# Two-layer adaptive-norm transformer with hybrid attention, dense FFN and mixture of experts

A Trainium2 kernel in Tile, and a series of changes to it. Each change is traced through the code, then its result is given.

The kernel keeps 256 token rows in two SBUF tiles `x[0]` and `x[1]` and applies attention mixes, a dense FFN and an expert layer to them. The weights that `wload` fetches arrive by DMA from the SP queue into staging tiles, and in `wsplit` ScalarE and VectorE split a loaded tile into `hi` and `lo` parts, so that `mm3` forms a near-fp32 product from three matmuls. In `moe` the router picks experts, `moe_gather` collects up to 128 rows of one expert with a one-hot matmul, and `moe_pass` runs the experts over seven column blocks, with an overflow round inside `tc.If` when an expert has more than 128 rows. PSUM has eight banks: two slots on tag `h`, two on `pj` and four on `acc`. Tile derives all semaphores from the tiles' accesses, and a tile takes its slot at its first write and returns it when all its accessors are done.

## The inputs

The reference program's inputs, by name, type and shape:

~~~text
x: float32 [1, 256, 1024]
c: float32 [1, 1024]
ada_w: float32 [2, 1024, 6144]
ada_b: float32 [2, 6144]
mix_norm_g: float32 [2, 1024]
ffn_norm_g: float32 [2, 1024]
w_in: float32 [2, 1024, 3016]
w_out: float32 [2, 1024, 1024]
diff_lambda: float32 [2, 4, 32]
diff_norm_g: float32 [2, 64]
mla_q_norm_g: float32 [2, 256]
mla_kv_norm_g: float32 [2, 128]
mla_w_uq: float32 [2, 256, 384]
mla_w_ukv: float32 [2, 128, 512]
band_rel_bias: float32 [2, 4, 257]
ffn_w1: float32 [1, 1024, 2816]
ffn_w3: float32 [1, 1024, 2816]
ffn_w2: float32 [1, 2816, 1024]
moe_router: float32 [1, 1024, 8]
moe_w1: float32 [1, 8, 1024, 3584]
moe_w3: float32 [1, 8, 1024, 3584]
moe_w2: float32 [1, 8, 3584, 1024]
final_norm_g: float32 [1024]
ffn1_pre_g_2: float32 [1, 1024]
ffn1_w_gate_2: float32 [1, 1024, 2816]
ffn1_w_up_2: float32 [1, 1024, 2816]
ffn1_w_down_2: float32 [1, 2816, 1024]
ffn1_post_g_2: float32 [1, 1024]
mix_pre_g_2: float32 [1, 1024]
w_qkv_2: float32 [1, 1024, 3072]
na_rel_bias_2: float32 [1, 8, 15, 31]
t5_rel_bias_2: float32 [8, 32]
na_out_g_2: float32 [1, 512]
dil_out_g_2: float32 [1, 512]
w_out_2: float32 [1, 1024, 1024]
mix_post_g_2: float32 [1, 1024]
ffn2_pre_g_2: float32 [1, 1024]
ffn2_w_gate_2: float32 [1, 1024, 2816]
ffn2_w_up_2: float32 [1, 1024, 2816]
ffn2_w_down_2: float32 [1, 2816, 1024]
ffn2_post_g_2: float32 [1, 1024]
~~~

## The kernel

This version passes the check below. Parts that the changes do not touch are left out, as marked.

~~~python
import math
from contextlib import ExitStack
import concourse.bass as bass
import concourse.tile as tile
from concourse import mybir
from concourse._compat import with_exitstack
F32 = mybir.dt.float32
F32R = mybir.dt.float32r
BF16 = mybir.dt.bfloat16
I32 = mybir.dt.int32
AF = mybir.ActivationFunctionType
ALU = mybir.AluOpType
AX = mybir.AxisListType
D = 1024
T = 128
NEG = -1e30
EPS = 1e-6
D_IN = 3016
D_FF = 2816
FFE = 3584
NE = 8
ADA = 6 * D
W_IN_BLOCKS = ((1696, 2208), (2208, 2504), (1184, 1696), (768, 1184), (0, 512), (512, 768), (2504, 3016))
FF_BLOCKS = ((0, 256),) + tuple((a, a + 512) for a in range(256, D_FF, 512))
FFE_BLOCKS = tuple((a, a + 512) for a in range(0, FFE, 512))
QKV_BLOCKS = tuple((i * 512, i * 512 + 512) for i in range(6))
HALVES = ((0, 512), (512, 1024))
CST_ATT = 4 * 128 + 4 * 256 + 128 + 256
CST_LC = 512
STAGES = 4
MOE_EXTRA = 4
FFN_EXTRA = 4
CST_GEN = 128 * 5 + 128
def up_granules(blocks):
    return [(kg * 4, 4, c0, c1) for c0, c1 in blocks for kg in range(2)]
def down_granules(blocks):
    return [(c0 // 128, (c1 - c0) // 128, n0, n1) for c0, c1 in blocks for n0, n1 in HALVES]
def out_granules():
    return [(kg * 4, 4, n0, n1) for kg in range(2) for n0, n1 in HALVES]
PLANS = {
# ... lines 41 to 49 left out
OFFS = {}
for _k, _p in PLANS.items():
    _o, _l = 0, []
    for _k0, _nk, _a, _b in _p:
        _l.append(_o)
        _o += 128 * _nk * (_b - _a)
    OFFS[_k] = (_l, _o)
COLS = {}
# ... lines 58 to 63 left out
NCOLS = _n
ROW_GM0, ROW_GF0, ROW_GM1, ROW_GF1, ROW_FIN, ROW_P1, ROW_PM, ROW_P2, ROW_OG = range(9)
@with_exitstack
def kernel_body(ctx: ExitStack, tc: tile.TileContext, a: dict, out: bass.AP):
    nc = tc.nc
    PS = bass.MemoryType.PSUM
    per = ctx.enter_context(tc.tile_pool(name="per", bufs=1))
    stp = ctx.enter_context(tc.tile_pool(name="stp", bufs=STAGES))
    spl = ctx.enter_context(tc.tile_pool(name="spl", bufs=4))
    wk = ctx.enter_context(tc.tile_pool(name="wk", bufs=2))
    psum = ctx.enter_context(tc.tile_pool(name="psum", bufs=4, space=PS))
    def hps(name="hps"):
        return psum.tile([T, 512], F32, tag="h", name=name, bufs=2)
    def pps(name="pps"):
        return psum.tile([T, 512], F32, tag="pj", name=name, bufs=2)
    def aps(name="aps"):
        return psum.tile([T, 512], F32, tag="acc", name=name)
    def small(shape, dt=F32, name="sm", bufs=2):
        return wk.tile(shape, dt, tag=f"{name}{shape[1]}", name=name, bufs=bufs)
    cols = per.tile([T, NCOLS], F32, name="cols")
    nc.scalar.dma_start(cols, a["cols"])
    gen = per.tile([T, CST_GEN], F32, name="gen")
    nc.scalar.dma_start(gen, a["cst_gen"])
    x = [per.tile([T, D], F32, name=f"x{t}") for t in range(2)]
    for t in range(2):
        nc.scalar.dma_start(x[t], a["x"][t * T:(t + 1) * T, :])
    ident = gen[:, 0:128]
    ones = gen[:, 128:256]
    bones = gen[:, 256:384]
# ... lines 93 to 95 left out
    def col(name):
        s, e = COLS[name]
        return cols[:, s:e]
    extra = {"pool": None, "n": 0, "free": 0}
    def wload(key, flat, i, base=0, pool=None, tag="st"):
        k0, nk, c0, c1 = PLANS[key][i]
        w = c1 - c0
        o = base + OFFS[key][0][i]
        if pool is None:
            pool = stp
            if extra["pool"] is not None:
                extra["n"] += 1
                if extra["n"] > STAGES and extra["n"] % 2:
                    pool, tag = extra["pool"], "sx"
        st = pool.tile([T, 2048], F32, tag=tag, name=tag)
        nc.sync.dma_start(st[:, :nk * w], flat[o:o + T * nk * w].rearrange("(p f) -> p f", p=T))
        return st, nk, w
    def stages(pool):
        extra["pool"] = pool
        extra["n"] = 0
    def wsplit(ld, pool=None, pre=""):
        st, nk, w = ld
        res = []
        for k in range(0, nk, 2):
            n = min(2, nk - k)
            hi = (pool or spl).tile([T, 1024], F32R, tag=pre + "hi", name="hi")
            lo = (pool or spl).tile([T, 1024], F32R, tag=pre + "lo", name="lo")
            src = st[:, k * w:(k + n) * w]
            nc.scalar.copy(hi[:, :n * w], src)
            nc.vector.tensor_tensor(lo[:, :n * w], src, hi[:, :n * w].bitcast(F32), op=ALU.subtract)
            for j in range(n):
                res.append((hi[:, j * w:(j + 1) * w], lo[:, j * w:(j + 1) * w]))
        return res
    def mm3(ps, xh, xl, wh, wl, start, stop):
        nc.tensor.matmul(ps, xh, wh, start=start, stop=False)
        nc.tensor.matmul(ps, xh, wl, start=False, stop=False)
        nc.tensor.matmul(ps, xl, wh, start=False, stop=stop)
    def split_to(hi, lo, src):
        nc.scalar.copy(hi, src)
        nc.vector.tensor_tensor(lo, src, hi.bitcast(F32), op=ALU.subtract)
    def rsqrt(v, y, u, z, r, scale):
        nc.vector.tensor_scalar(y.bitcast(I32), v.bitcast(I32), -0.5, float(0x5F3759DF), op0=ALU.mult, op1=ALU.add)
        def residue():
            if v.shape[-1] == 1:
                nc.vector.scalar_tensor_tensor(u, y, y, v, op0=ALU.mult, op1=ALU.mult)
            else:
                nc.vector.tensor_tensor(u, y, y, op=ALU.mult)
                nc.vector.tensor_tensor(u, u, v, op=ALU.mult)
# ... lines 144 to 150 left out
    def sum_tile(k):
        return small([T, 8], name=f"rs{k}")
    def rstd(s, parts, n, scale=1.0):
        v, y, u, z, r = (s[:, i:i + 1] for i in range(2, 7))
        if parts == 2:
            nc.vector.scalar_tensor_tensor(v, s[:, 0:1], n * EPS, s[:, 1:2], op0=ALU.add, op1=ALU.add)
        else:
            nc.vector.tensor_scalar(v, s[:, 0:1], n * EPS, None, op0=ALU.add)
        rsqrt(v, y, u, z, r, scale * math.sqrt(n))
        return r
    def rms(parts, n, k, scale=1.0):
        s = sum_tile(k)
        for i, p in enumerate(parts):
            j = wk.tile([T, p.shape[-1]], BF16, tag="junk", name="junk", bufs=2, padded_shape=[T, 512])
            nc.scalar.activation(j, p, AF.Square, accum_out=s[:, i:i + 1])
        return rstd(s, len(parts), n, scale)
    def halves(v):
        return [v[:, 0:512], v[:, 512:1024]]
    def norm_y(t):
        r = rms(halves(x[t]), D, f"x{t}")
        y = wk.tile([T, D], F32, tag="y", name="y", bufs=2)
        for h in range(2):
            nc.vector.tensor_scalar(halves(y)[h], halves(x[t])[h], r, None, op0=ALU.mult)
        return y
    def hT_tiles():
        return [(wk.tile([T, 8, T], F32R, tag="hT", name="hTh", bufs=4),
                 wk.tile([T, 8, T], F32R, tag="hT", name="hTl", bufs=4)) for _ in range(2)]
    def norm_tr(t, y):
        ps = []
        for c in range(0, 8, 4):
            p = hps("trn")
            for j in range(4):
                nc.tensor.transpose(p[:, j * T:(j + 1) * T], y[:, (c + j) * T:(c + j + 1) * T], ident)
            ps.append(p)
        return ps
    def norm_ev(t, y, ps, hT, gain, shift=None):
        for c, p in zip((0, 4), ps):
            full = y[:, c * T:(c + 4) * T].rearrange("p (a b) -> p a b", a=4)
# ... lines 189 to 200 left out
            split_to(hT[t][0][:, c:c + 4, :], hT[t][1][:, c:c + 4, :], full)
    def scaled_hT(t, hT, gain):
        for h in range(2):
            p = hps("trx")
# ... lines 205 to 212 left out
    def row_rstd(t, k):
        return rms(halves(x[t]), D, f"{k}{t}")
    def norm_hT(t, hT, gain, shift=None):
        y = norm_y(t)
        norm_ev(t, y, norm_tr(t, y), hT, gain, shift)
    s_col = per.tile([T, 8], F32, name="s_col")
    nc.scalar.activation(s_col, col("c"), AF.Silu)
    s_rep = wk.tile([T, 8, T], F32, tag="hT", name="s_rep", bufs=4)
    nc.vector.tensor_copy(s_rep, s_col.unsqueeze(2).to_broadcast([T, 8, T]))
    mods = {}
    def ada(l, sec, on_pe=()):
        base = l * OFFS["ada"][1]
        if on_pe:
            acc = wk.tile([T, D], F32, tag="hT", name="adacc", bufs=4)
        else:
            acc = wk.tile([T, D], F32, tag="y", name="adacc", bufs=2)
# ... lines 229 to 252 left out
        m = per.tile([T, 8], F32, name=f"mod{l}_{sec}")
        mods[l, sec] = m
        if on_pe:
            for h in range(2):
                nc.tensor.matmul(p[h], ones, halves(acc)[h], start=False, stop=True)
            for h in range(2):
                jk = wk.tile([T, 512], BF16, tag="junk", name="adj", bufs=2)
# ... lines 260 to 275 left out
    def load_row(r):
        row = wk.tile([T, D], F32, tag="row", name="row", bufs=2)
        nc.scalar.dma_start(row, a["rows"][r:r + 1, :].to_broadcast([T, D]))
        return row
# ... lines 280 to 293 left out
        def step(kg, t):
            if kg not in ws:
                ws[kg] = [wsplit(wload("w_out", flat, kg * 2 + n, base=base)) for n in range(2)]
            if acc[t] is None:
                acc[t] = [aps(f"o{t}{n}") for n in range(2)]
            for n in range(2):
                for k in range(4):
                    kk = kg * 4 + k
                    mm3(acc[t][n], oT[t][0][:, kk, :], oT[t][1][:, kk, :], *ws[kg][n][k], kk == 0, kk == 7)
            if kg == 1:
                post(t, acc[t])
        return step
    def gated_residual(row):
        def post(t, acc):
            for n in range(2):
                xs = halves(x[t])[n]
                nc.vector.tensor_tensor(acc[n], acc[n], halves(row)[n], op=ALU.mult)
                nc.vector.tensor_tensor(xs, acc[n], xs, op=ALU.add)
        return post
    def normed_residual(row, scale=1.0):
        def post(t, acc):
            r = rms(acc, D, f"p{t}", scale)
            for n in range(2):
                xs = halves(x[t])[n]
                nc.vector.scalar_tensor_tensor(acc[n], acc[n], r, halves(row)[n], op0=ALU.mult, op1=ALU.mult)
                nc.vector.tensor_tensor(xs, acc[n], xs, op=ALU.add)
        return post
    def dense_ffn(hT, w1, w3, w2, post, hook=None, r=None):
        with ExitStack() as es:
            fp = es.enter_context(tc.tile_pool(name="ffp", bufs=2, reuse_waits="tile"))
            stages(es.enter_context(tc.tile_pool(name="ffx", bufs=FFN_EXTRA, reuse_waits="tile")))
# ... lines 325 to 327 left out
            def transposes(b, g, t):
                nw = (FF_BLOCKS[b][1] - FF_BLOCKS[b][0]) // T
                p = hps("gtr")
                for j in range(nw):
                    nc.tensor.transpose(p[:, j * T:(j + 1) * T], g[t][:, j * T:(j + 1) * T], ident)
                gh = fp.tile([T, 512], F32R, tag=f"gh{t}", name="gh")
                gl = fp.tile([T, 512], F32R, tag=f"gl{t}", name="gl")
                split_to(gh[:, :nw * T], gl[:, :nw * T], p[:, :nw * T])
                return gh, gl
            prev = None
            for b in range(nb + 1):
                gT = [None, None]
                if b < nb:
                    w = FF_BLOCKS[b][1] - FF_BLOCKS[b][0]
                    hs = []
                    for wi, flat in enumerate((w1, w3)):
# ... lines 344 to 353 left out
                        if wi == 0:
                            for t in range(2):
                                s = fp.tile([T, 512], F32, tag="s", name="s", bufs=3)
                                nc.scalar.activation(s[:, :w], p[t][:, :w], AF.Silu, scale=r[t] if r else 1.0)
                                hs.append(s)
                        else:
                            g = []
                            for t in range(2):
                                gg = fp.tile([T, 512], F32, tag="g", name="g", bufs=4)
# ... lines 363 to 403 left out
    def evac(dst, src, act=2):
        ev[0] += 1
        if ev[0] % act:
            nc.scalar.copy(dst, src)
        else:
            nc.vector.tensor_copy(dst, src)
# ... lines 410 to 421 left out
    def pv(po, pt, heads, v, nk):
        nkc = nk // T
        for i, h in enumerate(heads):
            for kc in range(nkc):
                nc.tensor.matmul(po[:, i, :], pt[:, i, kc, :], v(h, kc), start=kc == 0, stop=kc == nkc - 1)
    def per_head(v, n):
        return v.unsqueeze(2).to_broadcast([T, v.shape[-1], n])
# ... lines 429 to 439 left out
    def mix1(l, hT, hook, post):
        base = l * OFFS["w_in"][1]
        with tc.tile_pool(name="ap", bufs=1, reuse_waits="tile") as ap:
            att = ap.tile([T, CST_ATT], F32, tag="att", name="att")
            nc.scalar.dma_start(att, a["cst_att"])
            oT = [(ap.tile([T, 8, T], F32R, name=f"oTh{t}"), ap.tile([T, 8, T], F32R, name=f"oTl{t}"))
                  for t in range(2)]
            NK = (128, 256)
            def alibi(t, h):
                return att[:, h * 128:(h + 1) * 128] if t == 0 else att[:, 512 + h * 256:512 + (h + 1) * 256]
            def mask(t):
                return att[:, 1536:1664] if t == 0 else att[:, 1664:1920]
            def dba(t, h):
                return dbias[:, h * 128:(h + 1) * 128] if t == 0 else dbias[:, 512 + h * 256:512 + (h + 1) * 256]
            def nat(bi, w, tag="nat", pad=512):
                p = project(hT, "w_in", a["w_in"], bi, base=base)
                r = []
                for t in range(2):
                    n = ap.tile([T, w], F32, tag=tag, name=f"nat{bi}{t}", bufs=4 if tag == "nat" else 2,
                                padded_shape=[T, pad])
                    nc.scalar.copy(n, p[t])
                    r.append(n)
                hook(bi)
                return r
            def qT_from(srcs, scale, name):
                q = ap.tile([T, 2, 256], F32, tag="qT", name=name, bufs=2)
                for t in range(2):
                    p = hps("qtr")
                    for c in range(2):
                        nc.tensor.transpose(p[:, c * T:(c + 1) * T], srcs[t][:, c * T:(c + 1) * T], ident)
                    nc.scalar.activation(q[:, :, t * T:(t + 1) * T],
                                         p[:, :256].rearrange("p (c q) -> p c q", c=2), AF.Copy, scale=scale)
                return q
            def kbd_from(srcs, name):
                kb = ap.tile([T, 2, 2, 256], F32, tag="kbd", name=name, bufs=4)
# ... lines 475 to 483 left out
            def kbd4_from(srcs, name):
                kb = ap.tile([T, 4, 256], F32, tag="kbd", name=name, bufs=4)
                nc.gpsimd.memset(kb, 0.0)
                p = hps("ktr4")
                for t in range(2):
                    nc.tensor.transpose(p[:, t * T:(t + 1) * T], srcs[t], ident)
                for g in range(4):
                    evac(kb[g * 32:(g + 1) * 32, g, :], p[g * 32:(g + 1) * 32, :256])
                return kb
            def pair_logits(t, qT, kb):
                nk = NK[t]
                cache = {}
                def f(h):
                    hp, i = divmod(h, 2)
                    if hp not in cache:
                        p = aps("lgp")
                        nc.tensor.matmul(p[:, :2 * nk].rearrange("p (a b) -> p a b", a=2),
                                         qT[:, hp, t * T:(t + 1) * T], kb[:, hp, :, :nk], start=True, stop=True)
                        cache[hp] = p
                    return cache[hp][:, i * nk:(i + 1) * nk]
                return f
            def lgt(n=4):
                return ap.tile([T, n, 256], F32, tag="lg", name="lg", bufs=2)
            def ptt():
                return ap.tile([T, 2, 2, T], F32, tag="pT", name="pT", bufs=3)
            def onat():
                return ap.tile([T, 256], F32, tag="k1", name="onat", bufs=4)
# ... lines 511 to 521 left out
            def unit(S, P):
                S()
                if pend[0] is not None:
                    pend[0]()
                pend[0] = P
            def flush():
                pend[0]()
                pend[0] = None
            def head_unit(t, ch, logits, bias, v, pre=None):
                nk = NK[t]
                st = {}
                def S():
                    lg = lgt()
                    if pre is not None:
                        pre(lg)
                    st["lg"] = lg
                    st["rc"], _ = softmax(t, nk, range(4), logits(), bias(lg), lg)
                def P():
                    finish(t, ch, st["lg"], st["rc"], v)
                return S, P
            a1 = nat(4, 512)
            a2 = nat(5, 256, "natv", 256)
            lamv = ap.tile([T, 160], F32, tag="k1", name="lamv", bufs=4, padded_shape=[T, 256])
# ... lines 545 to 562 left out
            def a_unit(t, c):
# ... lines 564 to 568 left out
                    def alog(i):
                        k = i // per_b
                        if k not in cache:
                            p = aps("alg")
                            nc.tensor.matmul(p.rearrange("p (a b) -> p a b", a=per_b), qTa[:, c, t * T:(t + 1) * T],
                                             kba[c][:, k * per_b:(k + 1) * per_b, :nk], start=True, stop=True)
                            cache[k] = p
                        i = i % per_b
                        return cache[k][:, i * nk:(i + 1) * nk]
# ... lines 578 to 580 left out
                def P():
# ... lines 582 to 604 left out
                    for h in range(4):
                        j = wk.tile([T, 64], BF16, tag="junk", name="junk", bufs=2, padded_shape=[T, 512])
# ... lines 607 to 620 left out
            for t in range(2):
                krep = ap.tile([T, 4, 32], F32, tag="k1", name="krep", bufs=4, padded_shape=[T, 8, 32])
# ... lines 623 to 626 left out
            for t in range(2):
# ... lines 628 to 630 left out
                sc = ap.tile([T, 256], F32, tag="k1", name="sc", bufs=4)
                first = True
                for c in range(2):
                    nh = 512 // nk
                    for g0 in range(0, 4, nh):
# ... lines 636 to 638 left out
                        rl = ap.tile([T, 512], F32, tag="rl", name="rl", bufs=2)
                        nc.scalar.activation(rl, p, AF.Relu)
                        for g in range(nh):
                            h = c * 4 + g0 + g
                            nc.vector.scalar_tensor_tensor(sc[:, :nk], rl[:, g * nk:(g + 1) * nk], wi[:, h:h + 1],
                                                           mask(t) if first else sc[:, :nk],
                                                           op0=ALU.mult, op1=ALU.add)
                            first = False
                for _ in range(8):
                    m8 = small([T, 8], name="m8")
                    nc.vector.max(m8, sc[:, :nk])
                    nc.vector.match_replace(sc[:, :nk], m8, sc[:, :nk], -3.4e38)
                nc.vector.tensor_scalar(sc[:, :nk], sc[:, :nk], -3.3e38, NEG, op0=ALU.is_gt, op1=ALU.mult)
                sels.append(sc)
            b1 = nat(3, 416)
            ust = stp.tile([T, 2048], F32, tag="st", name="ust")
# ... lines 655 to 658 left out
            qTb = ap.tile([96, 4, 256], F32, tag="kbd", name="qTb", bufs=4)
            kTb = ap.tile([96, 4, 256], F32, tag="kbd", name="kTb", bufs=4)
            vb = []
            def bc(v, n):
                return v.unsqueeze(1).to_broadcast([T, n, v.shape[-1]])
            for t in range(2):
                rp = rope[:, t * 64:(t + 1) * 64]
                cosd, sind = rp[:, 0:32], rp[:, 32:64]
                qy = ap.tile([T, 384], F32, tag="bq", name="qy", bufs=4)
# ... lines 668 to 672 left out
                for c in range(3):
                    nc.tensor.transpose(p[:, c * T:(c + 1) * T], qy[:, c * T:(c + 1) * T], ident)
                qyT = ap.tile([T, 384], F32, tag="bq", name="qyT", bufs=4)
                gq = col(f"qn{l}")
                for c in range(3):
                    g = gq[:, c:c + 1] if c < 2 else col(f"kvn{l}")
                    nc.scalar.activation(qyT[:, c * T:(c + 1) * T], p[:, c * T:(c + 1) * T], AF.Copy, scale=g)
                pq = hps("uqp")
                for c in range(2):
                    nc.tensor.matmul(pq[:, :384], qyT[:, c * T:(c + 1) * T], uq[:, c, :], start=c == 0, stop=c == 1)
                pk = hps("ukp")
                nc.tensor.matmul(pk, qyT[:, 256:384], ukv, start=True, stop=True)
                qn = ap.tile([T, 4, 96], F32, tag="bq", name="qn", bufs=4)
                kn = ap.tile([T, 4, 96], F32, tag="bq", name="kn", bufs=4)
                vt = ap.tile([T, 4, 64], F32, tag="vb", name="vb", bufs=2)
# ... lines 688 to 690 left out
                nc.scalar.copy(vt, pk4[:, :, 64:128])
                vb.append(vt)
                r1 = ap.tile([T, 4, 32], F32, tag="r1", name="r1", bufs=1)
                r2 = ap.tile([T, 4, 32], F32, tag="r2", name="r2", bufs=1)
# ... lines 695 to 703 left out
                for src, dst in ((qn, qTb), (kn, kTb)):
                    p = hps("bt2")
                    for h in range(4):
                        nc.tensor.transpose(p[:96, h * T:(h + 1) * T], src[:, h, :], ident)
                    evac(dst[:, :, t * T:(t + 1) * T], p[:96, :].rearrange("p (h q) -> p h q", h=4))
            def b_logits(t):
                def make():
                    nk = NK[t]
                    cache = {}
                    def blog(h):
                        hp, i = divmod(h, 2)
                        if hp not in cache:
                            cache[hp] = aps("blg")
                        sl = cache[hp][:, i * nk:(i + 1) * nk]
                        nc.tensor.matmul(sl, qTb[:, h, t * T:(t + 1) * T], kTb[:, h, :nk], start=True, stop=True)
                        return sl
                    return blog
                return make
            for t in range(2):
                unit(*head_unit(t, 2, b_logits(t), lambda lg, t=t: (lambda h: mask(t)),
                                lambda h, kc: vb[kc][:, h, :]))
            c1 = nat(2, 512)
            qTc = qT_from([c[:, 0:256] for c in c1], 0.125, "qTc")
            kbc = kbd_from([c[:, 256:512] for c in c1], "kbc")
            def c_unit(t):
                nk = NK[t]
                def pre(lg):
                    for h in range(4):
                        nc.vector.tensor_tensor(lg[:, h, :nk], alibi(t, h), sels[t][:, :nk], op=ALU.add)
                return head_unit(t, 4, lambda: pair_logits(t, qTc, kbc), lambda lg: (lambda h: lg[:, h, :nk]),
                                 lambda h, kc: c2[kc][:, h * 64:(h + 1) * 64], pre)
            unit(*c_unit(0))
            d1 = nat(6, 512)
            qTd = qT_from([c[:, 40:296] for c in c3], 0.125, "qTd")
            kbd = kbd_from([c[:, 0:256] for c in d1], "kbdd")
            dbias = stp.tile([T, 2048], F32, tag="st", name="dbias")
            nc.sync.dma_start(dbias[:, 0:4 * 384], a["dbias"][l])
            def d_unit(t):
                return head_unit(t, 6, lambda: pair_logits(t, qTd, kbd), lambda lg: (lambda h: dba(t, h)),
                                 lambda h, kc: d1[kc][:, 256 + h * 64:256 + (h + 1) * 64])
            step = out_proj(oT, a["w_out"], l * OFFS["w_out"][1], post)
            unit(*d_unit(0))
# ... lines 746 to 749 left out
            flush()
            step(1, 0)
            step(1, 1)
    def moe_gather(mp, rnd, e, posm, yh, yl, gain, shift):
        oh = []
        ps = [hps("gat") for _ in range(2)]
        for t in range(2):
            o = mp.tile([T, T], F32R, tag=f"oh{t}", name="oh")
            pcol = posm[t][:, e:e + 1]
            if rnd:
                pc2 = small([T, 1], name="pc2")
                nc.vector.tensor_scalar(pc2, pcol, float(-T), None, op0=ALU.add)
                pcol = pc2
            nc.vector.tensor_scalar(o, iota, pcol, None, op0=ALU.is_equal)
            oh.append(o)
            for n in range(2):
                for i, src in enumerate((yh[t], yl[t])):
                    nc.tensor.matmul(ps[n], o, src[:, n * 512:(n + 1) * 512], start=t + i == 0, stop=t + i == 2)
        xg = mp.tile([T, D], F32, tag="xg", name="xg", bufs=1)
        for n in range(2):
            nc.scalar.copy(halves(xg)[n], ps[n])
        xh = wk.tile([T, 8, T], F32R, tag="hT", name="xeh", bufs=4)
        xl = wk.tile([T, 8, T], F32R, tag="hT", name="xel", bufs=4)
        for c in range(0, 8, 4):
            p = hps("xtr")
            for j in range(4):
                nc.tensor.transpose(p[:, j * T:(j + 1) * T], xg[:, (c + j) * T:(c + j + 1) * T], ident)
            full = xg[:, c * T:(c + 4) * T].rearrange("p (a b) -> p a b", a=4)
            for j in range(4):
                nc.vector.tensor_scalar(full[:, j, :], p[:, j * T:(j + 1) * T], gain[:, c + j:c + j + 1],
                                        shift[:, c + j:c + j + 1], op0=ALU.mult, op1=ALU.add)
            split_to(xh[:, c:c + 4, :], xl[:, c:c + 4, :], full)
        p = hps("ohT")
        for t in range(2):
            nc.tensor.transpose(p[:, t * T:(t + 1) * T], oh[t].bitcast(F32), ident)
        ohT = mp.tile([T, 256], F32R, tag="ohT", name="ohT")
        nc.scalar.copy(ohT, p[:, :256])
        return xh, xl, ohT
    def moe_pass(mp, rnd, gate, posm, yh, yl, accs, grow, gain, shift, ld_fn, split_fn):
        nb = len(FFE_BLOCKS)
        def gather(e):
            return moe_gather(mp, rnd, e, posm, yh, yl, gain, shift)
        def scatter(e, acc, ohT):
            for n in range(2):
                sl = slice(n * 512, n * 512 + 512)
                eh = mp.tile([T, 512], F32R, tag="eh", name="eyh")
                el = mp.tile([T, 512], F32R, tag="el", name="eyl")
                split_to(eh, el, acc[n])
                for t in range(2):
                    p = hps("sct")
                    nc.tensor.matmul(p, ohT[:, t * T:(t + 1) * T], eh, start=True, stop=False)
                    nc.tensor.matmul(p, ohT[:, t * T:(t + 1) * T], el, start=False, stop=True)
                    if rnd or e == NE - 1:
                        tmp = mp.tile([T, 512], F32, tag="s", name="est")
                        nc.vector.scalar_tensor_tensor(tmp, p, gate[t][:, e:e + 1], grow[:, sl],
                                                       op0=ALU.mult, op1=ALU.mult)
                        nc.vector.tensor_tensor(x[t][:, sl], x[t][:, sl], tmp, op=ALU.add)
                    elif e == 0:
                        nc.vector.tensor_scalar(accs[t][:, sl], p, gate[t][:, e:e + 1], None, op0=ALU.mult)
                    else:
                        nc.vector.scalar_tensor_tensor(accs[t][:, sl], p, gate[t][:, e:e + 1], accs[t][:, sl],
                                                       op0=ALU.mult, op1=ALU.add)
        def transposes(g):
            p = hps("egt")
            for j in range(4):
                nc.tensor.transpose(p[:, j * T:(j + 1) * T], g[:, j * T:(j + 1) * T], ident)
            gh = mp.tile([T, 512], F32R, tag="gh", name="egh")
            gl = mp.tile([T, 512], F32R, tag="gl", name="egl")
            split_to(gh, gl, p)
            return gh, gl
        def down(acc, e, b, g):
            for n in range(2):
                ws = split_fn(ld_fn("e2", "e2", 2 * b + n, e))
                for k in range(4):
                    mm3(acc[n], g[0][:, k * T:(k + 1) * T], g[1][:, k * T:(k + 1) * T], *ws[k],
                        b == 0 and k == 0, b == nb - 1 and k == 3)
        nxt = gather(0)
        prev = None
        done = None
        for e in range(NE):
            xh, xl, ohT = nxt
            acc = [aps(f"eo{n}") for n in range(2)]
            for b in range(nb):
                s = None
                gT = None
                for wi, nm in enumerate(("e1", "e3")):
                    p = pps(f"eh{wi}")
                    for kg in range(2):
                        ws = split_fn(ld_fn("e1", nm, 2 * b + kg, e))
                        for k in range(4):
                            kk = kg * 4 + k
                            mm3(p, xh[:, kk, :], xl[:, kk, :], *ws[k], kk == 0, kk == 7)
                        if wi == 0 and kg == 0 and prev is not None:
                            gT = transposes(prev[0])
                    if wi == 0:
                        s = mp.tile([T, 512], F32, tag="s", name="es")
                        nc.scalar.activation(s, p, AF.Silu)
                    else:
                        g = mp.tile([T, 512], F32, tag="g", name="eg")
                        nc.vector.tensor_tensor(g, s, p, op=ALU.mult)
                if prev is not None:
                    down(prev[1], prev[2], prev[3], gT)
                if done is not None and b == 1:
                    scatter(*done)
                    done = None
                if b == 0 and e > 0:
                    done = (e - 1, prev[1], prev[4])
                prev = (g, acc, e, b, ohT)
                if b == nb - 3 and e + 1 < NE:
                    nxt = gather(e + 1)
                if rnd == 0 and e == NE - 1 and b == 3:
                    for t in range(2):
                        nc.vector.tensor_tensor(accs[t], accs[t], grow, op=ALU.mult)
                        nc.vector.tensor_tensor(x[t], x[t], accs[t], op=ALU.add)
        down(prev[1], prev[2], prev[3], transposes(prev[0]))
        scatter(prev[2], prev[1], prev[4])
    def moe():
        gain, shift = mods[1, 4], mods[1, 3]
        with tc.tile_pool(name="mo", bufs=1, reuse_waits="tile") as mo:
            yh = [mo.tile([T, D], F32R, name=f"yh{t}") for t in range(2)]
            yl = [mo.tile([T, D], F32R, name=f"yl{t}") for t in range(2)]
            router = mo.tile([T, 8, NE], F32, name="router")
            nc.scalar.dma_start(router, a["router"].rearrange("(c p) n -> p c n", p=T))
            rgain = mo.tile([T, 8, NE], F32, name="rgain")
            nc.vector.tensor_tensor(rgain, router, gain.unsqueeze(2).to_broadcast([T, 8, NE]), op=ALU.mult)
            p = hps("rb")
            for c in range(8):
                nc.tensor.matmul(p[:8, 0:1], router[:, c, :], shift[:, c:c + 1], start=c == 0, stop=c == 7)
            rbias = mo.tile([8, 1], F32, name="rbias")
            nc.scalar.copy(rbias, p[:8, 0:1])
            sel, gate, posm = [], [], []
            for t in range(2):
                y = norm_y(t)
                keep = mo.tile([T, 8, T], F32, tag="keep", name="keep")
                for c in range(0, 8, 4):
                    p = hps("trr")
                    for j in range(4):
                        nc.tensor.transpose(p[:, j * T:(j + 1) * T], y[:, (c + j) * T:(c + j + 1) * T], ident)
                    evac(keep[:, c:c + 4, :], p.rearrange("p (a b) -> p a b", a=4))
                p = pps("rl")
                for c in range(8):
                    nc.tensor.matmul(p[:8, :T], rgain[:, c, :], keep[:, c, :], start=c == 0, stop=c == 7)
                lt = mo.tile([8, T], F32, tag="lt", name="lt", bufs=2)
                nc.vector.tensor_scalar(lt, p[:8, :T], rbias, None, op0=ALU.add)
                p = pps("rlt")
                nc.tensor.transpose(p[:, :8], lt, ident[:8, :8])
                lr = mo.tile([T, 8], F32, name=f"rlog{t}")
                nc.vector.tensor_copy(lr, p[:, :8])
# ... lines 898 to 903 left out
                nc.vector.match_replace(wkk, m8b, lr, -3.4e38)
                s = mo.tile([T, 8], F32, name=f"sel{t}")
                nc.vector.tensor_scalar(s, wkk, -3.3e38, None, op0=ALU.is_lt)
                split_to(yh[t], yl[t], y)
                nm = small([T, 1], name="rnm")
                nc.vector.tensor_scalar(nm, m8[:, 0:1], -1.0, None, op0=ALU.mult)
                ex = small([T, 8], name="rex")
# ... lines 911 to 915 left out
                g = mo.tile([T, 8], F32, name=f"gate{t}")
                nc.vector.scalar_tensor_tensor(g, ex, e2, s, op0=ALU.mult, op1=ALU.mult)
                sel.append(s)
                gate.append(g)
            for t in range(2):
                p = hps("cum")
                if t == 1:
                    nc.tensor.matmul(p[:, :8], ones, sel[0], start=True, stop=False)
                nc.tensor.matmul(p[:, :8], tri, sel[t], start=t == 0, stop=True)
                pm = mo.tile([T, 8], F32, name=f"posm{t}")
                nc.vector.tensor_tensor(pm, p[:, :8], sel[t], op=ALU.mult)
                posm.append(pm)
            accs = [wk.tile([T, D], F32, tag="y", name=f"macc{t}", bufs=2) for t in range(2)]
            p = hps("cnt")
            nc.tensor.matmul(p[:, :8], ones, sel[0], start=True, stop=False)
            nc.tensor.matmul(p[:, :8], ones, sel[1], start=False, stop=True)
            mx = mo.tile([T, 1], F32, name="mx")
            nc.vector.tensor_reduce(mx, p[:, :8], axis=AX.X, op=ALU.max)
            mxi = mo.tile([T, 1], I32, name="mxi")
            nc.vector.tensor_copy(mxi, mx)
            early = {}
            for key, nm, i in (("e1", "e1", 0), ("e1", "e1", 1), ("e1", "e3", 0), ("e1", "e3", 1)):
                early[nm, i] = wload(key, a[nm], i)
            split = {k: wsplit(early[k]) for k in (("e1", 0), ("e1", 1))}
            most = nc.values_load(mxi[0:1, 0:1], min_val=0, max_val=256)
            grow = mods[1, 5]
            with tc.If(most > T):
                with tc.tile_pool(name="mq", bufs=1) as mq:
                    moe_pass(mq, 1, gate, posm, yh, yl, accs, grow, gain, shift,
                             lambda key, nm, i, e: wload(key, a[nm], i, base=e * OFFS[key][1], pool=mq, tag="ovs"),
                             lambda ld: wsplit(ld, pool=mq, pre="ov"))
            def load(key, nm, i, e):
                k = (nm, i)
                if e == 0 and k in split:
                    return split.pop(k)
                if e == 0 and k in early:
                    return early.pop(k)
                return wload(key, a[nm], i, base=e * OFFS[key][1])
            with tc.tile_pool(name="mp", bufs=2, reuse_waits="tile") as mp:
                with tc.tile_pool(name="mx", bufs=MOE_EXTRA, reuse_waits="tile") as mxp:
                    stages(mxp)
                    moe_pass(mp, 0, gate, posm, yh, yl, accs, grow, gain, shift, load,
                             lambda ld: ld if isinstance(ld, list) else wsplit(ld))
                    stages(None)
    def mix2(hT, r, then):
        with tc.tile_pool(name="bp", bufs=1, reuse_waits="tile") as ap:
            lc = ap.tile([T, 512], F32, name="lc")
            nc.scalar.dma_start(lc, a["cst_lc"])
            oT = [(ap.tile([T, 8, T], F32R, name=f"o2h{t}"), ap.tile([T, 8, T], F32R, name=f"o2l{t}"))
                  for t in range(2)]
            pend = [None]
            def unit(S, P):
                S()
                if pend[0] is not None:
                    pend[0]()
                pend[0] = P
            po = {}
            vs = []
            def project_nat(bi, dst=None):
                p = project(hT, "qkv", a["qkv"], bi)
                res = []
                for t in range(2):
                    n = ap.tile([T, 512], F32, tag="v2" if dst else "nat", name=f"n2{bi}{t}", bufs=4)
                    nc.scalar.activation(n, p[t], AF.Copy, scale=r[t])
                    res.append(n)
                return res
            def make_unit(g4, t, qT, kb, b3, v):
                grp, hf = divmod(g4, 2)
                st = {}
                def S():
                    cache = {}
                    def lgf(i):
                        hp, j = divmod(i, 2)
                        if hp not in cache:
                            p = aps("lg2")
                            nc.tensor.matmul(p.rearrange("p (a b) -> p a b", a=2), qT[:, hp, t * T:(t + 1) * T],
                                             kb[:, hp, :, :], start=True, stop=True)
                            cache[hp] = p
                        return cache[hp][:, j * 256:(j + 1) * 256]
                    lg = ap.tile([T, 4, 256], F32, tag="lg", name="lg2", bufs=3)
                    st["lg"] = lg
                    st["rc"], _ = softmax(t, 256, range(4), lgf, lambda i: b3[:, t, i, :], lg)
                def P():
                    lg, rc = st["lg"], st["rc"]
                    pt = ap.tile([T, 4, 2, T], F32, tag="pT", name="pT2", bufs=2)
                    transpose_p(ap, pt, lg, list(range(4)), 256)
                    p = aps("po2")[:, :256].rearrange("p (h e) -> p h e", h=4)
                    pv(p, pt, range(4), lambda i, kc: v[kc][:, (hf * 4 + i) * 64:(hf * 4 + i + 1) * 64], 256)
                    if hf == 0:
                        po[t] = ap.tile([T, 512], F32, tag="po", name="po", bufs=3), sum_tile(f"o{t}")
# ... lines 1006 to 1008 left out
                    j = wk.tile([T, 256], BF16, tag="junk", name="junk", bufs=2, padded_shape=[T, 512])
# ... lines 1010 to 1012 left out
                    r = rstd(ss, 2, 512)
                    nc.vector.scalar_tensor_tensor(o, o, r, halves(og)[grp], op0=ALU.mult, op1=ALU.mult)
                    put_oT(oT, t, grp * 4, o)
                return S, P
            og = ap.tile([T, D], F32, name="og")
            nc.scalar.dma_start(og, a["rows"][ROW_OG:ROW_OG + 1, :].to_broadcast([T, D]))
            row = load_row(ROW_PM)
            res = normed_residual(row)
            def post(t, acc):
                res(t, acc)
                then(t)
# ... lines 1024 to 1027 left out
            for g4 in range(4):
                qk = project_nat(bi)
                bi += 1
                if g4 % 2 == 0:
                    v = project_nat(bi, True)
                    bi += 1
                st = stp.tile([T, 2048], F32, tag="st", name="bst")
                nc.sync.dma_start(st, a["bias2"][g4])
                b3 = st.rearrange("p (t h k) -> p t h k", t=2, h=4)
                if g4 >= 2:
                    for t in range(2):
                        nc.vector.tensor_tensor(b3[:, t], b3[:, t],
                                                lc[:, t * 256:(t + 1) * 256].unsqueeze(1).to_broadcast([T, 4, 256]),
                                                op=ALU.add)
                qT = ap.tile([T, 2, 256], F32, tag="q2", name="q2", bufs=2)
                kb = ap.tile([T, 2, 2, 256], F32, tag="k2", name="k2", bufs=2)
                nc.gpsimd.memset(kb, 0.0)
                for t in range(2):
                    pp = hps("q2t")
                    for c in range(4):
                        nc.tensor.transpose(pp[:, c * T:(c + 1) * T], qk[t][:, c * T:(c + 1) * T], ident)
                    p4 = pp.rearrange("p (c q) -> p c q", c=4)
                    nc.scalar.activation(qT[:, :, t * T:(t + 1) * T], p4[:, 0:2, :], AF.Copy, scale=0.125)
# ... lines 1051 to 1068 left out
    def chain(*fs):
        def post(t, acc):
            fs[0](t, acc)
            for f in fs[1:]:
                f(t)
        return post
    def mix_hook(todo):
        def hook(bi):
            if todo and bi in (0, 3, 2):
                ada(*todo.pop(0))
        return hook
    def ffn_hook(todo):
        def hook(b):
            if todo and b > 0:
                ada(*todo.pop(0))
        return hook
    def lazy_norm(gain, shift):
        box = []
        def f(t):
            if not box:
                box.append(hT_tiles())
            norm_hT(t, box[0], gain(), shift() if shift else None)
        return f, box
# ... lines 1092 to 1100 left out
    fin = load_row(ROW_FIN)
    def deferred(gain, k):
        hT, r = [], [None, None]
        def f(t):
            if not hT:
                hT.extend(hT_tiles())
            scaled_hT(t, hT, gain)
            r[t] = row_rstd(t, k)
        return f, hT, r
    fgain = per.tile([T, 8], F32, name="fgain")
# ... lines 1111 to 1156 left out
def _t5_bucket(rel):
    import numpy as np
    n = np.abs(rel)
    large = 8 + (np.log(np.maximum(n, 1).astype(np.float32) / np.float32(8))
                 / np.float32(math.log(1024 / 8)) * np.float32(8)).astype(np.int32)
    large = np.minimum(large, 15)
    return np.where(rel > 0, 16, 0) + np.where(n < 8, n, large)
def _pack(w, key):
    import numpy as np
    parts = []
    for k0, nk, c0, c1 in PLANS[key]:
        parts.append(w[k0 * 128:(k0 + nk) * 128, c0:c1].reshape(nk, 128, c1 - c0).transpose(1, 0, 2).reshape(-1))
    return np.concatenate(parts)
def _layout(inp):
# ... lines 1171 to 1174 left out
    def cv(v):
        return v.reshape(-1, 128).T
# ... lines 1177 to 1179 left out
    cc += [np.tile(i["diff_norm_g"][l], 2)[:, None] for l in range(2)]
# ... lines 1181 to 1221 left out
def kernel(**inputs):
# ... lines 1223 to 1227 left out
    for name, v in _layout(inputs).items():
        arrays[f"in_{name}_dram"] = v
        aps[name] = nc.dram_tensor(f"in_{name}_dram", v.shape, mybir.dt.from_np(v.dtype), kind="ExternalInput").ap()
    out = nc.dram_tensor("out_0_dram", (256, D), F32, kind="ExternalOutput").ap()
# ... lines 1232 to 1236 left out
~~~

## The check

Each version is built for the chip and then run in the instruction-level simulator with its race detector on. The run must end, and the outputs must be finite and agree with the reference within bounds. A version can fail by a data race (a PSUM bank conflict among them), a semaphore race, a deadlock, NaN or inf, wrong values, a read of memory that it has not written, or a refusal by the build. The simulator fills memory that was never written with NaN and refuses most reads of bytes that still belong to an earlier tile. Tile gives a tile its slot at its first write; tiles of one tag take their slots in the order in which the code first writes them, while other ready work may be reordered; a deadlock over slots is found when the kernel is built.

## Change 1, to the kernel above

~~~diff
--- before.py
+++ after.py
@@ -889,7 +889,7 @@
                 p = pps("rl")
                 for c in range(8):
                     nc.tensor.matmul(p[:8, :T], rgain[:, c, :], keep[:, c, :], start=c == 0, stop=c == 7)
-                lt = mo.tile([8, T], F32, tag="lt", name="lt", bufs=2)
+                lt = mo.tile([8, T], F32, tag="lt", name="lt")
                 nc.vector.tensor_scalar(lt, p[:8, :T], rbias, None, op0=ALU.add)
                 p = pps("rlt")
                 nc.tensor.transpose(p[:, :8], lt, ident[:8, :8])
~~~

The change drops `bufs=2` from the `lt` tile in `moe`, so both values of `t` share the one buffer that pool `mo` gives tag `lt`. Two things are to be checked: whether the second `tensor_scalar` into `lt` waits until the transpose into `rlt` has read the first, and whether everything that releases the first `lt` can run without the second having been written.

`nc.vector.tensor_scalar(lt, p[:8, :T], rbias, None, op0=ALU.add)` writes `lt`, and `nc.tensor.transpose(p[:, :8], lt, ident[:8, :8])` reads it. Pool `mo` has `bufs=1`, so tag `lt` has one slot. That slot returns when both accessors are done, and the second `lt` takes it at its first write. The second `tensor_scalar` therefore waits for the first transpose.

That transpose writes `pps("rlt")`, on tag `pj` with two slots. First writes on the tag run `rl`, `rlt` for `t = 0`, then `rl`, `rlt` for `t = 1`. The first `rlt` thus has its slot before the second `rl` takes one, and besides that slot it needs only the first `lt` and `ident`. It is freed by `nc.vector.tensor_copy(lr, p[:, :8])`.

The second `rl` can take the tag's other slot, since the first `tensor_scalar` is by then done with the first `rl`, and holds it until the second `lt` is written. No step towards releasing the first `lt` reads the second, so the wait runs in one direction only and ends.

Verdict: it passes the check.

Result: the version passed the check.

## Change 2, on top of change 1

~~~diff
--- before.py
+++ after.py
@@ -785,7 +785,7 @@
         ohT = mp.tile([T, 256], F32R, tag="ohT", name="ohT")
         nc.scalar.copy(ohT, p[:, :256])
         return xh, xl, ohT
-    def moe_pass(mp, rnd, gate, posm, yh, yl, accs, grow, gain, shift, ld_fn, split_fn):
+    def moe_pass(mp, rnd, gate, posm, yh, yl, accs, grow, gain, shift, ld_fn, split_fn, first=None):
         nb = len(FFE_BLOCKS)
         def gather(e):
             return moe_gather(mp, rnd, e, posm, yh, yl, gain, shift)
@@ -823,7 +823,7 @@
                 for k in range(4):
                     mm3(acc[n], g[0][:, k * T:(k + 1) * T], g[1][:, k * T:(k + 1) * T], *ws[k],
                         b == 0 and k == 0, b == nb - 1 and k == 3)
-        nxt = gather(0)
+        nxt = first or gather(0)
         prev = None
         done = None
         for e in range(NE):
@@ -855,7 +855,7 @@
                 if b == 0 and e > 0:
                     done = (e - 1, prev[1], prev[4])
                 prev = (g, acc, e, b, ohT)
-                if b == nb - 3 and e + 1 < NE:
+                if b == (nb - 1 if rnd else nb - 3) and e + 1 < NE:
                     nxt = gather(e + 1)
                 if rnd == 0 and e == NE - 1 and b == 3:
                     for t in range(2):
@@ -937,8 +937,9 @@
             for key, nm, i in (("e1", "e1", 0), ("e1", "e1", 1), ("e1", "e3", 0), ("e1", "e3", 1)):
                 early[nm, i] = wload(key, a[nm], i)
             split = {k: wsplit(early[k]) for k in (("e1", 0), ("e1", 1))}
+            grow = mods[1, 5]
+            first = moe_gather(mo, 0, 0, posm, yh, yl, gain, shift)
             most = nc.values_load(mxi[0:1, 0:1], min_val=0, max_val=256)
-            grow = mods[1, 5]
             with tc.If(most > T):
                 with tc.tile_pool(name="mq", bufs=1) as mq:
                     moe_pass(mq, 1, gate, posm, yh, yl, accs, grow, gain, shift,
@@ -955,7 +956,7 @@
                 with tc.tile_pool(name="mx", bufs=MOE_EXTRA, reuse_waits="tile") as mxp:
                     stages(mxp)
                     moe_pass(mp, 0, gate, posm, yh, yl, accs, grow, gain, shift, load,
-                             lambda ld: ld if isinstance(ld, list) else wsplit(ld))
+                             lambda ld: ld if isinstance(ld, list) else wsplit(ld), first)
                     stages(None)
     def mix2(hT, r, then):
         with tc.tile_pool(name="bp", bufs=1, reuse_waits="tile") as ap:
~~~

The change gathers expert 0 of the first round before `tc.If`, passes it in as `first`, and moves the overflow round's next gather to its last block. Two things are to be checked: whether the four `hT` slots serve the pair held in `first` together with the pairs gathered inside `tc.If`, and whether the tiles `moe_gather` now places in `mo` fit in SBUF beside `mq`, `mp` and `mx`.

`first` takes `xeh` and `xel` from `wk`, tag "hT", `bufs=4`. Their last readers are expert 0's `mm3(p, xh[:, kk, :], xl[:, kk, :], ...)` in `moe_pass(mp, 0, ...)`, which stands after `tc.If`. Two of four slots are held when the block is reached.

Inside the block, `moe_pass(mq, 1, ...)` gathers eight pairs on that same tag. `gather(e + 1)` reads `posm`, `yh` and `yl`, nothing that expert `e` computes. Order on tag `h` puts it behind the `egt` tile of the last block, yet three of that block's four `e1`/`e3` granules come after `egt` and queue for the single `ovs` slot. The next pair is ready meanwhile, so two pairs can be live at once; with eight pairs on the tag, the block here asks for all four slots.

An `If` is scheduled as one unit, so it starts only with its four slots free. Two are free; the others return only through `mm3` calls behind the block. Block and readers wait for each other.

In `mo`, `oh0`, `oh1`, `ohT` and `xg` add 6 KiB per partition and take no part in this circle.

Verdict: it deadlocks.

Result: the version deadlocked.

~~~text
DeadlockException: Deadlock detected!
Tile hi_14223 (needed by I-14225, InstTensorCopy from kernel.py::124) is waiting for a slot of tag 'hi' (without tag= or offset=, a tile's tag is its name) of pool 'spl' (bufs=4); all of that tag's slots are held by hi_5202, hi_5206, hi_5210, hi_5214.
Tile row_23068 (needed by I-23069, InstDMACopy from kernel.py::278) is waiting for a slot of tag 'row' (without tag= or offset=, a tile's tag is its name) of pool 'wk' (bufs=2); all of that tag's slots are held by row_22946, row_3996.
Tile st_14322 (needed by I-14323, InstDMACopy from kernel.py::111) is waiting for a slot of tag 'st' (without tag= or offset=, a tile's tag is its name) of pool 'stp' (bufs=4); all of that tag's slots are held by st_14266, st_14297, st_5198, st_5200.
[cut]
~~~

## Change 3, on top of change 1

~~~diff
--- before.py
+++ after.py
@@ -765,11 +765,12 @@
             for n in range(2):
                 for i, src in enumerate((yh[t], yl[t])):
                     nc.tensor.matmul(ps[n], o, src[:, n * 512:(n + 1) * 512], start=t + i == 0, stop=t + i == 2)
-        xg = mp.tile([T, D], F32, tag="xg", name="xg", bufs=1)
+        xg = mp.tile([T, D], F32, tag="keep", name="xg", bufs=1)
         for n in range(2):
             nc.scalar.copy(halves(xg)[n], ps[n])
-        xh = wk.tile([T, 8, T], F32R, tag="hT", name="xeh", bufs=4)
-        xl = wk.tile([T, 8, T], F32R, tag="hT", name="xel", bufs=4)
+        pool, tag, bufs = (mp, "xe", 2) if rnd else (wk, "hT", 4)
+        xh = pool.tile([T, 8, T], F32R, tag=tag, name="xeh", bufs=bufs)
+        xl = pool.tile([T, 8, T], F32R, tag=tag, name="xel", bufs=bufs)
         for c in range(0, 8, 4):
             p = hps("xtr")
             for j in range(4):
@@ -785,7 +786,7 @@
         ohT = mp.tile([T, 256], F32R, tag="ohT", name="ohT")
         nc.scalar.copy(ohT, p[:, :256])
         return xh, xl, ohT
-    def moe_pass(mp, rnd, gate, posm, yh, yl, accs, grow, gain, shift, ld_fn, split_fn):
+    def moe_pass(mp, rnd, gate, posm, yh, yl, accs, grow, gain, shift, ld_fn, split_fn, first=None):
         nb = len(FFE_BLOCKS)
         def gather(e):
             return moe_gather(mp, rnd, e, posm, yh, yl, gain, shift)
@@ -823,7 +824,7 @@
                 for k in range(4):
                     mm3(acc[n], g[0][:, k * T:(k + 1) * T], g[1][:, k * T:(k + 1) * T], *ws[k],
                         b == 0 and k == 0, b == nb - 1 and k == 3)
-        nxt = gather(0)
+        nxt = first or gather(0)
         prev = None
         done = None
         for e in range(NE):
@@ -855,7 +856,7 @@
                 if b == 0 and e > 0:
                     done = (e - 1, prev[1], prev[4])
                 prev = (g, acc, e, b, ohT)
-                if b == nb - 3 and e + 1 < NE:
+                if b == (nb - 1 if rnd else nb - 3) and e + 1 < NE:
                     nxt = gather(e + 1)
                 if rnd == 0 and e == NE - 1 and b == 3:
                     for t in range(2):
@@ -937,8 +938,9 @@
             for key, nm, i in (("e1", "e1", 0), ("e1", "e1", 1), ("e1", "e3", 0), ("e1", "e3", 1)):
                 early[nm, i] = wload(key, a[nm], i)
             split = {k: wsplit(early[k]) for k in (("e1", 0), ("e1", 1))}
+            grow = mods[1, 5]
+            first = moe_gather(mo, 0, 0, posm, yh, yl, gain, shift)
             most = nc.values_load(mxi[0:1, 0:1], min_val=0, max_val=256)
-            grow = mods[1, 5]
             with tc.If(most > T):
                 with tc.tile_pool(name="mq", bufs=1) as mq:
                     moe_pass(mq, 1, gate, posm, yh, yl, accs, grow, gain, shift,
@@ -955,7 +957,7 @@
                 with tc.tile_pool(name="mx", bufs=MOE_EXTRA, reuse_waits="tile") as mxp:
                     stages(mxp)
                     moe_pass(mp, 0, gate, posm, yh, yl, accs, grow, gain, shift, load,
-                             lambda ld: ld if isinstance(ld, list) else wsplit(ld))
+                             lambda ld: ld if isinstance(ld, list) else wsplit(ld), first)
                     stages(None)
     def mix2(hT, r, then):
         with tc.tile_pool(name="bp", bufs=1, reuse_waits="tile") as ap:
~~~

The change hoists expert 0's gather above `tc.If` as `first`, puts `xg` on tag `keep`, and gives the overflow round its own two-slot tag `xe`, gathering at its last block. Two things are to be checked: whether all `mm3` reads of one `xe` pair precede the next pair's first write, and whether `xg` takes the `keep` slot in `mo` only after the router matmuls have read it.

In the overflow round `xe` has two slots, one pair. Expert `e`'s last `mm3` on that pair is at `b = 6`, and `gather(e + 1)` now stands behind it at `b == nb - 1`. The next `nc.scalar.copy(hi, src)` into `xh` waits until those readers are done. While it waits, both `xtr` tiles are freed, because `tensor_scalar` moves them into `full`, a view of `xg`. The `egt` tile of `b = 6` got its `h` slot before the gather did. Everything that the last `mm3` calls need therefore precedes the waiting copy, and no circle forms. The pair in `first` holds two `hT` slots across `tc.If`, whose body no longer uses that tag.

In `mo`, `keep` and `xg` are both 4 KiB per partition on a one-slot tag. The router matmuls read `keep` to make `rl`; from it come `lt`, `lr`, `sel`, `posm`, `oh` and finally the `gat` rows copied into `xg`. The write of `xg` thus depends on the router's reads, and it also waits for the slot. In `mq` and `mp` the tag holds only `xg`.

Verdict: it passes the check.

Result: the version passed the check.

## Change 4, on top of change 3

~~~diff
--- before.py
+++ after.py
@@ -28,7 +28,7 @@
 CST_ATT = 4 * 128 + 4 * 256 + 128 + 256
 CST_LC = 512
 STAGES = 4
-MOE_EXTRA = 4
+MOE_EXTRA = 5
 FFN_EXTRA = 4
 CST_GEN = 128 * 5 + 128
 def up_granules(blocks):
@@ -750,7 +750,7 @@
             flush()
             step(1, 0)
             step(1, 1)
-    def moe_gather(mp, rnd, e, posm, yh, yl, gain, shift):
+    def moe_gather(mp, rnd, e, posm, yh, yl):
         oh = []
         ps = [hps("gat") for _ in range(2)]
         for t in range(2):
@@ -775,21 +775,17 @@
             p = hps("xtr")
             for j in range(4):
                 nc.tensor.transpose(p[:, j * T:(j + 1) * T], xg[:, (c + j) * T:(c + j + 1) * T], ident)
-            full = xg[:, c * T:(c + 4) * T].rearrange("p (a b) -> p a b", a=4)
-            for j in range(4):
-                nc.vector.tensor_scalar(full[:, j, :], p[:, j * T:(j + 1) * T], gain[:, c + j:c + j + 1],
-                                        shift[:, c + j:c + j + 1], op0=ALU.mult, op1=ALU.add)
-            split_to(xh[:, c:c + 4, :], xl[:, c:c + 4, :], full)
+            split_to(xh[:, c:c + 4, :], xl[:, c:c + 4, :], p.rearrange("p (a b) -> p a b", a=4))
         p = hps("ohT")
         for t in range(2):
             nc.tensor.transpose(p[:, t * T:(t + 1) * T], oh[t].bitcast(F32), ident)
         ohT = mp.tile([T, 256], F32R, tag="ohT", name="ohT")
         nc.scalar.copy(ohT, p[:, :256])
         return xh, xl, ohT
-    def moe_pass(mp, rnd, gate, posm, yh, yl, accs, grow, gain, shift, ld_fn, split_fn, first=None):
+    def moe_pass(mp, rnd, gate, posm, yh, yl, accs, grow, ld_fn, split_fn, first=None):
         nb = len(FFE_BLOCKS)
         def gather(e):
-            return moe_gather(mp, rnd, e, posm, yh, yl, gain, shift)
+            return moe_gather(mp, rnd, e, posm, yh, yl)
         def scatter(e, acc, ohT):
             for n in range(2):
                 sl = slice(n * 512, n * 512 + 512)
@@ -878,6 +874,13 @@
                 nc.tensor.matmul(p[:8, 0:1], router[:, c, :], shift[:, c:c + 1], start=c == 0, stop=c == 7)
             rbias = mo.tile([8, 1], F32, name="rbias")
             nc.scalar.copy(rbias, p[:8, 0:1])
+            wide = []
+            for v in (gain, shift):
+                ps = [aps("wide") for _ in range(2)]
+                for c in range(8):
+                    nc.tensor.matmul(ps[c // 4][:, c % 4 * T:(c % 4 + 1) * T], v[:, c:c + 1].to_broadcast([T, T]), ident,
+                                     start=True, stop=True)
+                wide.append(ps)
             sel, gate, posm = [], [], []
             for t in range(2):
                 y = norm_y(t)
@@ -939,11 +942,11 @@
                 early[nm, i] = wload(key, a[nm], i)
             split = {k: wsplit(early[k]) for k in (("e1", 0), ("e1", 1))}
             grow = mods[1, 5]
-            first = moe_gather(mo, 0, 0, posm, yh, yl, gain, shift)
+            first = moe_gather(mo, 0, 0, posm, yh, yl)
             most = nc.values_load(mxi[0:1, 0:1], min_val=0, max_val=256)
             with tc.If(most > T):
                 with tc.tile_pool(name="mq", bufs=1) as mq:
-                    moe_pass(mq, 1, gate, posm, yh, yl, accs, grow, gain, shift,
+                    moe_pass(mq, 1, gate, posm, yh, yl, accs, grow,
                              lambda key, nm, i, e: wload(key, a[nm], i, base=e * OFFS[key][1], pool=mq, tag="ovs"),
                              lambda ld: wsplit(ld, pool=mq, pre="ov"))
             def load(key, nm, i, e):
@@ -956,7 +959,7 @@
             with tc.tile_pool(name="mp", bufs=2, reuse_waits="tile") as mp:
                 with tc.tile_pool(name="mx", bufs=MOE_EXTRA, reuse_waits="tile") as mxp:
                     stages(mxp)
-                    moe_pass(mp, 0, gate, posm, yh, yl, accs, grow, gain, shift, load,
+                    moe_pass(mp, 0, gate, posm, yh, yl, accs, grow, load,
                              lambda ld: ld if isinstance(ld, list) else wsplit(ld), first)
                     stages(None)
     def mix2(hT, r, then):
~~~

The change removes `gain` and `shift` from `moe_gather`, splits the transposed rows straight from PSUM, builds four `wide` tiles in `moe`, and raises `MOE_EXTRA` to 5. Two things are to be checked: whether the rows reaching `xh` and `xl` carry `gain` and `shift` before the expert matmuls, and whether the `wide` tiles give back their `acc` slots before `moe_pass` writes its `eo` tiles.

`norm_y` makes `y` as `x[t]` times the row's `rstd`, and `split_to(yh[t], yl[t], y)` stores it without modulation. `moe_gather` picks rows of `yh` and `yl` with the one-hot `oh`, copies them to `xg`, transposes them, and now runs `split_to` on `p` directly. The removed `tensor_scalar` was the line that multiplied by `gain` and added `shift` on this path. `rgain` and `rbias` still carry them, but only into the router logits. So the experts are chosen from modulated rows, while `mm3` feeds `e1` and `e3` with the bare normalised rows.

The `wide` tiles are four `[T, 512]` tiles on tag `acc`, exactly its four slots. Matmuls write them and `wide.append(ps)` keeps them, but no line reads `wide`. Their only accessors are those matmuls, so the slots return when these end, before any `eo` tile is written. That place holds.

Each expert's SwiGLU therefore runs on inputs without scale and shift. Its output is multiplied by `gate` and `grow` and added into `x`, so the final rows come out with wrong values.

Verdict: it gives wrong values.

Result: the version gave wrong values.

~~~text
output 0 (1, 256, 1024): relative error 1.493e-01 (under 2e-2 is asked for); farthest at (0, 124, 160): 1.107161283493042 for 2.8092455863952637
~~~

## Change 5, on top of change 3

~~~diff
--- before.py
+++ after.py
@@ -28,7 +28,7 @@
 CST_ATT = 4 * 128 + 4 * 256 + 128 + 256
 CST_LC = 512
 STAGES = 4
-MOE_EXTRA = 4
+MOE_EXTRA = 5
 FFN_EXTRA = 4
 CST_GEN = 128 * 5 + 128
 def up_granules(blocks):
@@ -750,7 +750,7 @@
             flush()
             step(1, 0)
             step(1, 1)
-    def moe_gather(mp, rnd, e, posm, yh, yl, gain, shift):
+    def moe_gather(mp, rnd, e, posm, yh, yl):
         oh = []
         ps = [hps("gat") for _ in range(2)]
         for t in range(2):
@@ -775,21 +775,17 @@
             p = hps("xtr")
             for j in range(4):
                 nc.tensor.transpose(p[:, j * T:(j + 1) * T], xg[:, (c + j) * T:(c + j + 1) * T], ident)
-            full = xg[:, c * T:(c + 4) * T].rearrange("p (a b) -> p a b", a=4)
-            for j in range(4):
-                nc.vector.tensor_scalar(full[:, j, :], p[:, j * T:(j + 1) * T], gain[:, c + j:c + j + 1],
-                                        shift[:, c + j:c + j + 1], op0=ALU.mult, op1=ALU.add)
-            split_to(xh[:, c:c + 4, :], xl[:, c:c + 4, :], full)
+            split_to(xh[:, c:c + 4, :], xl[:, c:c + 4, :], p.rearrange("p (a b) -> p a b", a=4))
         p = hps("ohT")
         for t in range(2):
             nc.tensor.transpose(p[:, t * T:(t + 1) * T], oh[t].bitcast(F32), ident)
         ohT = mp.tile([T, 256], F32R, tag="ohT", name="ohT")
         nc.scalar.copy(ohT, p[:, :256])
         return xh, xl, ohT
-    def moe_pass(mp, rnd, gate, posm, yh, yl, accs, grow, gain, shift, ld_fn, split_fn, first=None):
+    def moe_pass(mp, rnd, gate, posm, yh, yl, accs, grow, ld_fn, split_fn, first=None):
         nb = len(FFE_BLOCKS)
         def gather(e):
-            return moe_gather(mp, rnd, e, posm, yh, yl, gain, shift)
+            return moe_gather(mp, rnd, e, posm, yh, yl)
         def scatter(e, acc, ohT):
             for n in range(2):
                 sl = slice(n * 512, n * 512 + 512)
@@ -878,6 +874,13 @@
                 nc.tensor.matmul(p[:8, 0:1], router[:, c, :], shift[:, c:c + 1], start=c == 0, stop=c == 7)
             rbias = mo.tile([8, 1], F32, name="rbias")
             nc.scalar.copy(rbias, p[:8, 0:1])
+            wide = []
+            for v in (gain, shift):
+                ps = [aps("wide") for _ in range(2)]
+                for c in range(8):
+                    nc.tensor.matmul(ps[c // 4][:, c % 4 * T:(c % 4 + 1) * T], v[:, c:c + 1].to_broadcast([T, T]), ident,
+                                     start=True, stop=True)
+                wide.append(ps)
             sel, gate, posm = [], [], []
             for t in range(2):
                 y = norm_y(t)
@@ -905,6 +908,10 @@
                 nc.vector.match_replace(wkk, m8b, lr, -3.4e38)
                 s = mo.tile([T, 8], F32, name=f"sel{t}")
                 nc.vector.tensor_scalar(s, wkk, -3.3e38, None, op0=ALU.is_lt)
+                for n in range(2):
+                    yn = halves(y)[n]
+                    nc.vector.tensor_tensor(yn, yn, wide[0][n], op=ALU.mult)
+                    nc.vector.tensor_tensor(yn, yn, wide[1][n], op=ALU.add)
                 split_to(yh[t], yl[t], y)
                 nm = small([T, 1], name="rnm")
                 nc.vector.tensor_scalar(nm, m8[:, 0:1], -1.0, None, op0=ALU.mult)
@@ -939,11 +946,11 @@
                 early[nm, i] = wload(key, a[nm], i)
             split = {k: wsplit(early[k]) for k in (("e1", 0), ("e1", 1))}
             grow = mods[1, 5]
-            first = moe_gather(mo, 0, 0, posm, yh, yl, gain, shift)
+            first = moe_gather(mo, 0, 0, posm, yh, yl)
             most = nc.values_load(mxi[0:1, 0:1], min_val=0, max_val=256)
             with tc.If(most > T):
                 with tc.tile_pool(name="mq", bufs=1) as mq:
-                    moe_pass(mq, 1, gate, posm, yh, yl, accs, grow, gain, shift,
+                    moe_pass(mq, 1, gate, posm, yh, yl, accs, grow,
                              lambda key, nm, i, e: wload(key, a[nm], i, base=e * OFFS[key][1], pool=mq, tag="ovs"),
                              lambda ld: wsplit(ld, pool=mq, pre="ov"))
             def load(key, nm, i, e):
@@ -956,7 +963,7 @@
             with tc.tile_pool(name="mp", bufs=2, reuse_waits="tile") as mp:
                 with tc.tile_pool(name="mx", bufs=MOE_EXTRA, reuse_waits="tile") as mxp:
                     stages(mxp)
-                    moe_pass(mp, 0, gate, posm, yh, yl, accs, grow, gain, shift, load,
+                    moe_pass(mp, 0, gate, posm, yh, yl, accs, grow, load,
                              lambda ld: ld if isinstance(ld, list) else wsplit(ld), first)
                     stages(None)
     def mix2(hT, r, then):
~~~

The change moves `gain` and `shift` from `moe_gather` into `moe`, where `wide` PSUM tiles scale and shift `y` in place before `split_to`, and raises `MOE_EXTRA` to 5. Two things are to be checked: whether the router's transposes read `y` before it is overwritten, and whether the four `wide` tiles stay valid through `t=1` and release their `acc` slots before the `eo` tiles need them.

The `trr` transposes read `y` in code order before `nc.vector.tensor_tensor(yn, yn, wide[0][n], op=ALU.mult)` overwrites it. Tile tracks this write after read, so VectorE waits for TensorE, and the router sees the unscaled `y` that `rgain` and `rbias` expect. `split_to(yh[t], yl[t], y)` follows both in-place steps. Each matmul into `wide` has `ident` as moving operand and column `c` broadcast as stationary, so every partition receives `v[n, c]` at feature `c * 128 + n`. For every slot that holds a row the one-hot gather only selects that row, so modulating before the gather equals modulating after it; a slot without a row has no entry in `ohT` and scatters nothing.

`wide` is two vectors times two halves: four tiles, all four `acc` slots. Their last readers are the steps for `t = 1`. The printed loop body otherwise takes PSUM through `hps` and `pps` only, and those steps need `y` and `wide`, nothing from an expert. The `eo` tiles are first written in `down`, later in the code, and wait for these releases. Four `start=True` matmuls share one bank, but they write disjoint columns, and, as the Trainium skill's PSUM page states, the flag clears bits and not data.

Verdict: it passes the check.

Result: the version passed the check.
